# A change to a kernel

A Trainium2 kernel in Tile. Each change is traced through the code before it is run; then its result is given, and at the end why.

## The inputs

From the reference program:

~~~python
D_MODEL = 1024
BATCH = 1
SEQ = 1024
DEPTH = 2
DEC_BATCH = 1
DEC_SEQ = 64
PAST_LEN = 512
CHUNK = 64
N_MIXERS = 2
N_ATTN_LAYERS = (DEPTH + 1) // 2
N_SSM_LAYERS = DEPTH // 2
N_HEADS = 16
N_KV_HEADS = 4
HEAD_DIM = D_MODEL // N_HEADS
Q_PER_KV = N_HEADS // N_KV_HEADS
QKV_DIM = (N_HEADS + 2 * N_KV_HEADS) * HEAD_DIM
ROT_DIM = HEAD_DIM // 4
ROPE_THETA = 500000.0
WINDOW = 128
BAND_CHUNKS = WINDOW // CHUNK
GROUP_SIZE = 16
N_GROUPS = D_MODEL // GROUP_SIZE
STATE_DIM = 64
D_FF = 2816
CONV_WIDTH = 3
NORM_EPS = 1e-6
NEG_INF = -1e30
kernel_name = 'swa_sink_s5_convffn_stream_step'
_drawn_inputs = setup_inputs
def setup_inputs(seed: int = 0) -> dict:
    key = jax.random.key(seed)
    ks = iter(jax.random.split(key, 40))
    f32 = jnp.float32
    def nrm(shape, scale=1.0):
        return jax.random.normal(next(ks), shape, f32) * scale
    na, ns = N_ATTN_LAYERS, N_SSM_LAYERS
    win_rows = min(WINDOW, PAST_LEN)
    lam_im = jnp.pi * jnp.arange(STATE_DIM, dtype=f32)[None, None, :] + nrm((ns, N_GROUPS, STATE_DIM), 0.01)
    return {
        'x_prompt': nrm((BATCH, SEQ, D_MODEL)),
        'x_sample': nrm((DEC_BATCH, DEC_SEQ, D_MODEL)),
        'cache_k': nrm((na, DEC_BATCH, win_rows, N_KV_HEADS, HEAD_DIM)),
        'cache_v': nrm((na, DEC_BATCH, win_rows, N_KV_HEADS, HEAD_DIM)),
        'state_ssm_re': nrm((ns, DEC_BATCH, N_GROUPS, STATE_DIM), 0.5),
        'state_ssm_im': nrm((ns, DEC_BATCH, N_GROUPS, STATE_DIM), 0.5),
        'cache_conv': nrm((DEPTH, DEC_BATCH, CONV_WIDTH - 1, 2 * D_FF)),
        'g_pre_mix': 1.0 + nrm((DEPTH, D_MODEL), 0.05),
        'g_post_mix': 1.0 + nrm((DEPTH, D_MODEL), 0.05),
        'g_pre_ffn': 1.0 + nrm((DEPTH, D_MODEL), 0.05),
        'g_post_ffn': 1.0 + nrm((DEPTH, D_MODEL), 0.05),
        'w_qkv': nrm((na, D_MODEL, QKV_DIM), D_MODEL ** -0.5),
        'b_qkv': nrm((na, QKV_DIM), 0.02),
        'attn_sinks': nrm((na, N_HEADS), 0.5),
        'w_o': nrm((na, D_MODEL, D_MODEL), D_MODEL ** -0.5),
        'b_o': nrm((na, D_MODEL), 0.02),
        'ssm_lam_re': -0.5 + nrm((ns, N_GROUPS, STATE_DIM), 0.01),
        'ssm_lam_im': lam_im,
        'ssm_log_dt': jax.random.uniform(next(ks), (ns, N_GROUPS), f32, math.log(1e-3), math.log(1e-1)),
        'ssm_b_re': nrm((ns, N_GROUPS, STATE_DIM, GROUP_SIZE), (2 * GROUP_SIZE) ** -0.5),
        'ssm_b_im': nrm((ns, N_GROUPS, STATE_DIM, GROUP_SIZE), (2 * GROUP_SIZE) ** -0.5),
        'ssm_c_re': nrm((ns, N_GROUPS, GROUP_SIZE, STATE_DIM), (2 * STATE_DIM) ** -0.5),
        'ssm_c_im': nrm((ns, N_GROUPS, GROUP_SIZE, STATE_DIM), (2 * STATE_DIM) ** -0.5),
        'ssm_d': nrm((ns, D_MODEL)),
        'w_glu': nrm((ns, D_MODEL, 2 * D_MODEL), D_MODEL ** -0.5),
        'b_glu': nrm((ns, 2 * D_MODEL), 0.02),
        'w_up': nrm((DEPTH, D_MODEL, 2 * D_FF), D_MODEL ** -0.5),
        'conv_w': nrm((DEPTH, CONV_WIDTH, 2 * D_FF), CONV_WIDTH ** -0.5),
        'conv_b': nrm((DEPTH, 2 * D_FF), 0.02),
        'w_down': nrm((DEPTH, D_FF, D_MODEL), D_FF ** -0.5),
    }
def setup_inputs(seed=0):
    import zlib
    import numpy as np
    out = dict(_drawn_inputs(seed))
    spreads = {}
    factors = {'attn_sinks': 8.0, 'ssm_lam_re': 15.91, 'b_glu': 3.101}
    for name, (base, spread) in spreads.items():
        noise = np.random.default_rng([zlib.crc32(name.encode()), seed]).standard_normal(out[name].shape)
        drawn = base * np.exp(spread * noise) if base else spread * noise
        out[name] = jnp.asarray(drawn.astype(out[name].dtype))
    for name, factor in factors.items():
        out[name] = (out[name] * factor).astype(out[name].dtype)
    return out
~~~

## The kernel

This version passes the check below. Parts that the changes do not touch are left out, as marked.

~~~python
import math
from contextlib import ExitStack, contextmanager
import concourse.bass as bass
import concourse.tile as tile
from concourse import mybir
from concourse._compat import with_exitstack
F32 = mybir.dt.float32
F32R = mybir.dt.float32r
I32 = mybir.dt.int32
AF = mybir.ActivationFunctionType
ALU = mybir.AluOpType
AX = mybir.AxisListType
P = 128
D = 1024
KD = 8
SEQ, DEC, PAST = 1024, 64, 512
T = SEQ + DEC
BLK = [(0, 384), (384, 384), (768, 320)]
DFF = 2816
KF = DFF // P
MAGIC = 0x5F3759DF
AHEAD = 2
LOW = 1500
NC_ = 137
OKT, OBC, OCC, OSN, PRM = 138, 266, 394, 522, 660
HALVES = ((slice(0, 64), slice(64, 128)), (slice(64, 128), slice(0, 64)))
class Core:
    def __init__(self, ctx, tc, a):
        self.ctx, self.tc, self.nc, self.a = ctx, tc, tc.nc, a
        nc = self.nc
        pool = lambda n, **k: ctx.enter_context(tc.tile_pool(name=n, bufs=1, **k))
        self.ready, self.wsrc = [], [("w_qk", 8), ("w_qk", 0), ("w_qk", 1), ("w_v", 0), ("w_v", 1)] + [("w_qk", m) for m in (2, 3, 9, 4, 5, 6, 7)]
        self.wsrc += [("w_o", m) for m in range(KD)]
        for i in range(2):
            for c in range(KF // 2 + 1):
                up = [("w_up", i, m + e) for m in (2 * c, 2 * c + 1) for e in (0, KF)] if c < KF // 2 else []
                down = [("w_down", i, 2 * c - 2 + e) for e in range(2)] if c > 0 else []
                k = 2 if c < KF // 2 - 1 else 4
                self.wsrc += up[:k] + down + up[k:] + [None] * (k == 4 and c < KF // 2)
            if i == 0:
                self.wsrc.append(None)
                self.wsrc += [("w_glu", m + e) for m in range(KD) for e in (0, KD)]
        self.const = pool("const")
        self.wts = pool("wts")
# ... lines 45 to 48 left out
        self.ps = pool("ps", space=bass.MemoryType.PSUM)
        self.dram = pool("dr", space=bass.MemoryType.DRAM)
        jp = self.col_minus_row()
        self.ident = self.const.tile([P, P], F32, name="ident")
        nc.vector.tensor_scalar(self.ident, jp, 0.0, None, op0=ALU.is_equal)
        self.ones = self.const.tile([P, 1], F32, name="ones")
        nc.vector.memset(self.ones, 1.0 / D)
        self.eps = self.const.tile([P, 1], F32, name="eps")
        nc.vector.memset(self.eps, 1e-6)
        pp = a["pp"]
        self.pp = self.const.tile([P, pp.shape[1]], F32, name="ppt")
        nc.sync.dma_start(self.pp, pp)
        self.nsnk = self.const.tile([P, 8], F32, name="nsnk")
        nc.vector.tensor_scalar(self.nsnk, self.pp[:, PPO["snk"]:PPO["snk"] + 8], -1.0, None, op0=ALU.mult)
    def col_minus_row(self):
        jp = self.t4([P, P], "jp", I32)
        self.nc.gpsimd.iota(jp, pattern=[[1, P]], base=0, channel_multiplier=-1)
        return jp
    def bt(self, pool, b, name, dt=F32):
        n = BLK[b][1]
        if b < 2:
            return pool.tile([P, KD, n], dt, name=name, tag=pool.name + "A", bufs=4 if pool is self.blk else 2)
        return pool.tile([P, KD, n], dt, name=name, tag=pool.name + "B", bufs=2 if pool is self.blk else 1)
    def t4(self, shape, name, dt=F32):
        return self.tmp.tile(shape, dt, name=name, tag="t4", bufs=5)
    def big(self, shape, name, dt=F32R):
        return self.wts.tile(shape, dt, name=name, tag="big", bufs=6)
    def order(self, x, first):
        dep = mybir.DependencyInfo(mybir.DependencyClass.NoSync, mybir.DependencyReason.DATA)
        self.tc.add_manual_dep(x.ins, first.ins.name, dep, reason="order")
    @contextmanager
    def later(self, n):
        p = self.tc.cur_priority
        self.tc.cur_priority = p + n
        yield
        self.tc.cur_priority = p
    @contextmanager
    def boundary(self, nsq=2):
        self.nsq = nsq
        with self.tc.tile_pool(name="bd", bufs=1) as self.bd:
            yield
    def n2(self, n, name):
        return self.bd.tile([P, 2, n], F32, name=name, bufs=self.nsq if name == "sqa" else 2)
    def pt(self, shape, name):
        return self.prep.tile(shape, F32, name=name, tag="pt", bufs=2)
    def mm_ps(self, name="mm"):
        return self.ps.tile([P, 512], F32, name=name, tag="mm", bufs=6)
    def sm_ps(self, name, i):
        return self.ps.tile([P, 512], F32, name=name, tag=f"sm{i}", bufs=1)
    @staticmethod
    def staged(units, beside=()):
        live = []
        beside = iter(beside)
        for u in units + [None] * 8:
            if u is not None:
                live.append(u)
            for v in list(reversed(live)):
                if next(v, StopIteration) is StopIteration:
                    live.remove(v)
            next(beside, None)
        for _ in beside:
            pass
    @staticmethod
    def tail_order(n, k):
        return [(m, b) for m in range(n - k) for b in range(3)] + [(m, b) for b in range(3) for m in range(n - k, n)]
    def unit(self, src):
        self.load_ahead(1 + AHEAD)
        x, w = self.ready.pop(0)
        assert x is src or x == src, "order of use"
        return w
    def load_ahead(self, n):
        while len(self.wsrc) and len(self.ready) < n and self.wsrc[0] is not None:
            x = self.wsrc.pop(0)
            self.ready.append((x, self.load_unit(x)))
    def load_unit(self, src):
        nc = self.nc
        ap = self.a[src[0]]
        for i in src[1:]:
            ap = ap[i]
        raw = self.wts.tile([P, D], F32, name="raw", bufs=2)
        nc.sync.dma_start(raw, ap)
        if src[0] == "w_down" and src[2] >= KF - 2:
            w = self.blk.tile([P, 2, D], F32R, name="whl", tag="blkB", bufs=2)
        else:
            w = self.big([P, 2, D], "whl")
        nc.scalar.activation(w[:, 0], raw, AF.Copy)
        nc.vector.tensor_sub(w[:, 1], raw, w[:, 0].bitcast(F32))
        return w
    def mm3(self, out, w, sl, xh, xl, start, stop):
        nc = self.nc
        nc.tensor.matmul(out, w[:, 0, sl], xl, start=start, stop=False)
        nc.tensor.matmul(out, w[:, 0, sl], xh, start=False, stop=False)
        nc.tensor.matmul(out, w[:, 1, sl], xh, start=False, stop=stop)
    def rstd(self, src, n, tag, root, extra=False, bcast=True, first=False, alt=None, pe=False):
        nc = self.nc
        cuts = [(c, min(c + P, n)) for c in range(0, n, P)] + ([(n - P, n)] if extra else [])
        nt = len(cuts)
        st = [self.mm_ps("st")[:, 0:1] for _ in cuts] if pe else None
        acc = None
        for q in range(4):
            sq = self.n2(n, tag)
            xq = src[:, 2 * q:2 * q + 2]
            if first:
                nc.gpsimd.tensor_mul(sq, xq, xq)
            else:
                nc.scalar.activation(sq, xq, AF.Square)
            if pe:
                self.summed = nc.vector.tensor_add(sq[:, 0], sq[:, 0], sq[:, 1])
                for (c, e), o in zip(cuts, st):
                    nc.tensor.matmul(o[:e - c], sq[:, 0, c:e], self.ones, start=q == 0, stop=q == 3)
            elif q:
                nc.vector.tensor_add(acc, acc, sq)
            else:
                acc = sq
        pr = self.sm_ps("pr", int(tag == "sqb") if alt is None else alt)
        if not pe:
            self.summed = nc.vector.tensor_add(acc[:, 0], acc[:, 0], acc[:, 1])
            st = [pr[:, 384 + i:385 + i] for i in range(nt)]
            for (c, e), o in zip(cuts, st):
                nc.tensor.matmul(o[:e - c], acc[:, 0, c:e], self.ones, start=True, stop=True)
        v = self.small.tile([P, 4, 4], F32, name="nv" + tag, bufs=3)
        x, hx, r, t = (v[:, i, :nt] for i in range(4))
        w = n % P
        if pe:
            parts = [(slice(0, e - c), slice(i, i + 1), st[i][:e - c]) for i, (c, e) in enumerate(cuts)]
        else:
            parts = [(slice(0, u), slice(i, j), pr[:u, 384 + i:384 + j])
                     for u, i, j in ((P, 0, n // P), (w, n // P, n // P + 1), (P, n // P + 1, nt)) if u and j > i and j <= nt]
        if w:
            nc.vector.memset(v, 1.0)
        for p, c, o in parts:
            if root:
                nc.scalar.activation(x[p, c], o, AF.Sqrt, bias=self.eps[p])
                nc.vector.tensor_scalar(hx[p, c], o, 1e-6, -0.5, op0=ALU.add, op1=ALU.mult)
            else:
                nc.vector.tensor_scalar(x[p, c], o, 1e-6, None, op0=ALU.add)
        if root:
            nc.vector.reciprocal(r, x)
            self.refine(r, t, hx)
        else:
            self.inv_root(x, hx, r, t)
        for i, (c, e) in enumerate(cuts[:(n + P - 1) // P] if bcast else []):
            w = e - c
            nc.tensor.transpose(pr[:, c:e], r[:w, i:i + 1].to_broadcast([w, P]), self.ident[:w, :w])
        return pr, r
    def refine(self, r, t, hx):
        nc = self.nc
        nc.vector.tensor_mul(t, r, r)
        nc.vector.tensor_mul(t, t, hx)
        nc.vector.scalar_tensor_tensor(r, t, 1.5, r, op0=ALU.add, op1=ALU.mult)
    def inv_root(self, x, hx, r, t):
        nc = self.nc
        ri = r.bitcast(I32)
        nc.vector.tensor_scalar(ri, x.bitcast(I32), 1, None, op0=ALU.logical_shift_right)
        nc.vector.tensor_scalar(hx, x, -0.5, None, op0=ALU.mult)
        nc.vector.tensor_scalar(ri, ri, -1.0, float(MAGIC), op0=ALU.mult, op1=ALU.add)
        for _ in range(3):
            self.refine(r, t, hx)
    def pre_norm(self, xt, b, g, rb, root=True, extra=None):
        nc = self.nc
        t0, n = BLK[b]
        hh, hl = self.bt(self.blk, b, "hh", F32R), self.bt(self.blk, b, "hl", F32R)
        for k in range(KD):
            gk = g[:, k:k + 1]
            nc.scalar.activation(hh[:, k], xt[:, k], AF.Copy, scale=gk)
            nc.vector.scalar_tensor_tensor(hl[:, k], xt[:, k], gk, hh[:, k].bitcast(F32), op0=ALU.mult, op1=ALU.subtract)
        pr, r = self.rstd(xt, n, "sqb", root, bool(extra), first=extra is not None)
        nc.scalar.activation(rb[:, t0:t0 + n], pr[:, :n], AF.Copy)
        return hh, hl, r
    def post_norm(self, y, b, g, xsrc, root, roomy, out=None):
        nc = self.nc
        n = BLK[b][1]
        if out is not None:
            x = self.blk.tile([P, KD, n], F32, name="xl", tag="blkA", bufs=4)
            xs = [x[:, q:q + 2] for q in range(0, KD, 2)]
        else:
            xs = [self.t4([P, 2, n], "xl") if roomy else self.n2(n, "xl") for _ in range(4)]
        for q in range(4):
            nc.sync.dma_start(xs[q], xsrc[:, 2 * q:2 * q + 2])
        pr, _ = self.rstd(y, n, "sqa", root, alt=b % 2 if out is not None or roomy else None)
        def apply(yields=None):
            for q in range(4):
                for k in range(2 * q, 2 * q + 2):
                    x = nc.vector.scalar_tensor_tensor(y[:, k], y[:, k], g[:, k:k + 1], pr[:, :n], op0=ALU.mult, op1=ALU.mult)
                    if yields is not None and k == 4:
                        self.order(x, yields)
                (nc.vector if q % 2 else nc.gpsimd).tensor_add(y[:, 2 * q:2 * q + 2], y[:, 2 * q:2 * q + 2], xs[q])
                if out is not None:
                    nc.sync.dma_start(out[:, 2 * q:2 * q + 2], y[:, 2 * q:2 * q + 2])
        return apply
    def ffn(self, i, h, rb, after, side=None):
        nc, tc, a = self.nc, self.tc, self.a
# ... lines 241 to 244 left out
        cst = self.small.tile([P, 44, 2, 2], F32, name="cst", bufs=1)
        def up_start(m):
            w = self.unit(("w_up", i, m))
            u = self.t4([P, T + 4], "u")
            nc.vector.memset(u[:, 0:2], 0.0)
            c0 = off["cc"] + (i * 44 + m) * 2
            nc.vector.tensor_copy(u[:, SEQ + 2:SEQ + 4], self.pp[:, c0:c0 + 2])
            return w, u
        def up_block(w, u, b):
            t0, n = BLK[b]
            ps = self.mm_ps()
            for k in range(KD):
                self.mm3(ps[:, :n], w, slice(k * P, (k + 1) * P), h[b][0][:, k], h[b][1][:, k], k == 0, k == KD - 1)
            np_ = min(n, SEQ - t0)
            nc.vector.tensor_mul(u[:, t0 + 2:t0 + 2 + np_], rb[:, t0:t0 + np_], ps[:, :np_])
            if np_ < n:
                nc.vector.tensor_mul(u[:, SEQ + 4:], rb[:, SEQ:], ps[:, np_:n])
        def up_tile(m):
            if m in first:
                w, u = first.pop(m)
            else:
                w, u = up_start(m)
                for b in range(3):
                    up_block(w, u, b)
            nc.vector.tensor_copy(cst[:, m], bass.AP(tensor=u.tensor, offset=u[:, SEQ:SEQ + 2].offset,
                                                     ap=[u.ap[0], [T + 2 - SEQ, 2], [1, 2]]))
            t = self.t4([P, T + 2], "t")
            nc.scalar.activation(t, u[:, 0:T + 2], AF.Identity, bias=cb(m), scale=cw(0, m))
            nc.vector.scalar_tensor_tensor(t, u[:, 1:T + 3], cw(1, m), t, op0=ALU.mult, op1=ALU.add)
            nc.vector.scalar_tensor_tensor(t, u[:, 2:T + 4], cw(2, m), t, op0=ALU.mult, op1=ALU.add)
            return t
        def g_tile(f):
            ta = up_tile(f)
            nc.scalar.activation(ta, ta, AF.Gelu_apprx_tanh)
            tb = up_tile(KF + f)
            nc.vector.tensor_mul(ta[:, :SEQ], ta[:, :SEQ], tb[:, :SEQ])
            nc.vector.tensor_mul(ta[:, SEQ + 2:], ta[:, SEQ + 2:], tb[:, SEQ + 2:])
            gp = self.big([P, 2, T], "g")
            for s, d, n in ((0, 0, SEQ), (SEQ + 2, SEQ, DEC)):
                nc.scalar.activation(gp[:, 0, d:d + n], ta[:, s:s + n], AF.Copy)
                nc.vector.tensor_sub(gp[:, 1, d:d + n], ta[:, s:s + n], gp[:, 0, d:d + n].bitcast(F32))
            return gp
        def down(pairs, last):
            ws = [[self.unit(("w_down", i, 2 * c + k)) for k in range(2)] for c, _ in pairs]
            def part(b, js):
                t0, n = BLK[b]
                start = pairs[0][0] == 0
                if start:
                    y[b] = self.bt(self.yp, b, "y")
                src = [(ws[j][k], pairs[j][1][k]) for j in js for k in range(2)]
                for m in range(KD):
                    ps = self.mm_ps()
                    for w, x in src:
                        self.mm3(ps[:, :n], w, slice(m * P, (m + 1) * P), x[:, 0, t0:t0 + n], x[:, 1, t0:t0 + n],
                                 w is src[0][0], w is src[-1][0])
                    if start:
                        nc.scalar.activation(y[b][:, m], ps[:, :n], AF.Copy)
                    else:
                        nc.vector.tensor_add(y[b][:, m], y[b][:, m], ps[:, :n])
            for b in range(3):
                for js in ([range(len(pairs))] if b else [[j] for j in range(len(pairs))]):
                    part(b, js)
                if last:
                    after(b, y[b])
        first = {m: up_start(m) for m in (0, KF, 1)}
        for b in range(3):
            for w, u in first.values():
                up_block(w, u, b)
        prev = None
        for c in range(KF // 2):
            gs = []
            f_ = 2 * c
            for k in range(2):
                gs.append(g_tile(2 * c + k))
                if prev is not None and k == 0 and c < KF // 2 - 1:
                    down([(c - 1, prev)], False)
                for _ in range(1 if f_ + k < 3 else 2):
                    if side is not None:
                        with self.later(LOW):
                            next(side, None)
            prev, prev2 = gs, prev
        nc.gpsimd.dma_start(a["o_conv"][i], cst.rearrange("p m s j -> p (m s j)"))
        if side is not None:
            for _ in side:
                pass
        self.wsrc.pop(0)
        self.load_ahead(2 + AHEAD)
        with self.boundary(3):
            down([(KF // 2 - 2, prev2), (KF // 2 - 1, prev)], True)
    def attention(self, h, rb, after):
        nc, tc, a = self.nc, self.tc, self.a
        off = PPO
        with tc.tile_pool(name="at", bufs=1) as ap:
            kT = ap.tile([P, 2, T + P], F32, name="kT")
            vt = ap.tile([P, 10, 2 * P], F32, name="vt")
            cs = self.big([P, 2, T], "cs", F32)
            bv = self.t4([P, 2 * P], "bv")
            nc.gpsimd.dma_start(cs, a["rope"])
            nc.gpsimd.dma_start(bv, a["b_v"].to_broadcast([P, 2 * P]))
            nc.gpsimd.dma_start(kT[:, :, T:], a["cache_k"])
            nc.gpsimd.dma_start(vt[:, 9], a["cache_v"])
            swap = [i + 8 if i < 8 else i - 8 if i < 16 else i for i in range(32)]
            q = [None] * 3
            def rope_tile(m, dst, ps_of=self.mm_ps):
                w = self.unit(("w_qk", m))
                for b, (t0, n) in enumerate(BLK):
                    ps = ps_of()
                    for k in range(KD):
                        self.mm3(ps[:, :n], w, slice(k * P, (k + 1) * P), h[b][0][:, k], h[b][1][:, k], k == 0, k == KD - 1)
                    x = self.t4([P, 2, n], "rx")
                    bc = off["bqkv"] + m
                    nc.vector.tensor_mul(x[:, 0], rb[:, t0:t0 + n], ps[:, :n])
                    nc.scalar.activation(x[:, 0], x[:, 0], AF.Identity, bias=self.pp[:, bc:bc + 1])
                    nc.vector.stream_shuffle(x[:, 1], x[:, 0], swap)
                    nc.gpsimd.tensor_mul(x[:, 1], x[:, 1], cs[:, 1, t0:t0 + n])
                    nc.vector.tensor_mul(x[:, 0], x[:, 0], cs[:, 0, t0:t0 + n])
                    nc.vector.tensor_add(dst(b), x[:, 0], x[:, 1])
                    yield
# ... lines 363 to 370 left out
            for tt in range(9):
                b = min(tt // 3, 2)
                o = tt * P - BLK[b][0] if tt < 8 else BLK[2][1] - P
                ps = self.mm_ps()
                for k in range(KD):
                    w, s = wv[k // 4], slice((k % 4) * 256, (k % 4) * 256 + 256)
                    hh, hl = h[b][0][:, k, o:o + P], h[b][1][:, k, o:o + P]
                    nc.tensor.matmul(ps[:, :256], hl, w[:, 0, s], start=k == 0, stop=False)
                    nc.tensor.matmul(ps[:, :256], hh, w[:, 0, s], start=False, stop=False)
                    nc.tensor.matmul(ps[:, :256], hh, w[:, 1, s], start=False, stop=k == KD - 1)
                i = tt - 3 * b if tt < 8 else 3
                nc.vector.scalar_tensor_tensor(vt[:, tt], ps[:, :256], h[b][2][:, i:i + 1], bv, op0=ALU.mult, op1=ALU.add)
# ... lines 383 to 390 left out
            def scores(c, p):
                b = min(c // 6, 2)
                t0 = c * 64 - BLK[b][0]
                odd = c == 16 or c % 2 == 1
                nk = 64 * min(c + 1, 3) if c < 16 else 192
# ... lines 396 to 403 left out
                qb = qbs[c % len(qbs)]
                nc.vector.tensor_copy(qb[:64, :, 0], q[b][:64, p * 4:p * 4 + 4, t0:t0 + 64])
                nc.vector.tensor_copy(qb[64:, :, 1], q[b][64:, p * 4:p * 4 + 4, t0:t0 + 64])
                bg = self.big([P, 2, D], "ptT", F32)
                pt = bg[:, 0].rearrange("q (j e k) -> q j e k", j=4, e=4)
# ... lines 409 to 416 left out
                s4 = self.small.tile([P, 5, 4], F32, name="s4", bufs=3)
                mx, nm, sm, es, rr = (s4[:, i] for i in range(5))
                sps = []
                for jj in range(2):
                    ps = self.mm_ps("sps")[:, :2 * nk].rearrange("q (j k) -> q j k", j=2)
                    for j in range(2):
                        nc.tensor.matmul(ps[:, j], qb[:, 2 * jj + j].rearrange("d a q -> d (a q)"), kT[:, p, k0:k0 + nk],
                                         start=True, stop=True)
                    nc.vector.tensor_reduce(mx[:, 2 * jj:2 * jj + 2], ps, axis=AX.X, op=ALU.max)
                    sps.append(ps)
# ... lines 427 to 439 left out
                for i in range(first, 2):
                    ps = self.mm_ps("tps")
                    for j in range(4):
                        nc.tensor.transpose(ps[:, j * P:(j + 1) * P], pt[:, j, 2 * i:2 * i + 2].rearrange("q e k -> q (e k)"),
                                            self.ident)
                    nc.scalar.activation(tT[:, i], ps, AF.Copy)
                yield
                po = self.sm_ps("po", 0)
                for e in range(2):
                    for i in range(first, 2):
                        nc.tensor.matmul(po[64 * e:64 * e + 64, :256],
                                         vt[:, tiles[i], (2 * p + e) * 64:(2 * p + e) * 64 + 64],
                                         tT[:, i].rearrange("k (j a q) -> k a j q", j=4, a=2)[:, e], start=i == first, stop=i == 1)
                pr = po[:, :256].rearrange("d (j q) -> d j q", j=4)
                if p == 0:
                    nc.vector.tensor_copy(q[b][:, 0:4, t0:t0 + 64], pr)
                else:
                    oo = [x[:, 4:8, t0:t0 + 64] for x in oh[b]]
                    nc.scalar.activation(oo[0], pr, AF.Copy)
                    nc.vector.tensor_sub(oo[1], pr, oo[0].bitcast(F32))
            def rest():
                other = lambda: self.sm_ps("gq", 1)
                yield from k_tile(1, other)
                for m in range(4, 8):
                    yield from q_tile(m, other)
            def half():
                for j in range(2):
                    w = self.unit(("w_o", j))
                    for m in range(2 * j, 2 * j + 2):
                        for b, (t0, n) in enumerate(BLK):
                            ps = self.sm_ps("go", 1)
                            for k in range(4):
                                o = (m % 2) * 512 + k * P
                                self.mm3(ps[:, :n], w, slice(o, o + P), oh[b][0][:, k], oh[b][1][:, k], k == 0, k == 3)
                            nc.scalar.activation(q[b][:, m], ps[:, :n], AF.Identity, bias=bo(m))
                            yield
# ... lines 476 to 479 left out
            def whole(m, b, ps):
                t0, n = BLK[b]
                i = 2 + m // 2 if m < 4 else m
                if i not in ws:
                    ws[i] = self.unit(("w_o", i))
                for k in range(4, KD) if m < 4 else range(KD):
                    o = (m % 2) * 512 + k * P - 512 if m < 4 else k * P
                    self.mm3(ps[:, :n], ws[i], slice(o, o + P), oh[b][0][:, k], oh[b][1][:, k], k == 4 * (m < 4), k == KD - 1)
                if m < 4:
                    nc.vector.tensor_add(q[b][:, m], q[b][:, m], ps[:, :n])
                else:
                    nc.scalar.activation(q[b][:, m], ps[:, :n], AF.Identity, bias=bo(m))
# ... lines 492 to 509 left out
        with self.boundary():
            for m, b in self.tail_order(KD, 4):
                if m >= 4 or b >= 1:
                    whole(m, b, self.mm_ps())
                if m == KD - 1:
                    after(b, q[b])
    def ssm_setup(self):
        nc, a = self.nc, self.a
        NG = 64
        self.prm = self.dram.tile([P, NG, PRM], F32, name="prm")
        self.kd = self.dram.tile([NG * 32, 15, 16], F32, name="kd")
        self.sd = self.dram.tile([P, NG, 2, 16], F32, name="sd")
        self.cf = self.const.tile([P, 5, NG], F32, name="cf")
        self.sg = self.const.tile([P, 2], F32, name="sg")
        nc.vector.memset(self.sg[:64, 0:1], -1.0)
        nc.vector.memset(self.sg[64:, 0:1], 1.0)
        nc.vector.memset(self.sg[:64, 1:2], 1.0)
        nc.vector.memset(self.sg[64:, 1:2], -1.0)
    def ssm_small(self):
        nc, a = self.nc, self.a
        V = nc.vector
        NG = 64
        ta = self.prep.tile([P, 4, 2, 138], F32, name="tab").rearrange("p a b c -> p (a b c)")[:, :12 * NG].rearrange("p (a g) -> p a g", a=12)
        tb = self.prep.tile([P, 4, P], F32, name="t2").rearrange("p a b -> p (a b)")[:, :4 * NG].rearrange("p (a g) -> p a g", a=4)
# ... lines 534 to 538 left out
        MUL, ADD, SUB = ALU.mult, ALU.add, ALU.subtract
        def exp(out, x):
            big = 12582912.0 + 127.0
            ts(T1, x, 1.4426950408889634, MUL, big, ADD)
            ts(T2, T1, big, SUB)
            V.scalar_tensor_tensor(T3, T2, -0.693145751953125, x, op0=MUL, op1=ADD)
            V.scalar_tensor_tensor(T3, T2, -1.42860677e-6, T3, op0=MUL, op1=ADD)
            V.tensor_scalar(T1.bitcast(I32), T1.bitcast(I32), 23, None, op0=ALU.logical_shift_left)
            ts(T2, T3, 1.0 / 40320, MUL)
            for k in range(7, 0, -1):
                V.scalar_tensor_tensor(T2, T2, 1.0 / math.factorial(k), T3, op0=ADD, op1=MUL)
            V.scalar_tensor_tensor(out, T2, 1.0, T1, op0=ADD, op1=MUL)
# ... lines 551 to 574 left out
        pr, pi = pw
# ... lines 576 to 620 left out
    def ssm_chunk(self, q):
        nc, a = self.nc, self.a
        G, V = nc.gpsimd, nc.vector
# ... lines 624 to 630 left out
        bc = self.prep.tile([P, 4, 144], F32, name="bc", bufs=1)
        pw = self.prep.tile([P, 4, 2, 16], F32, name="pw")
# ... lines 633 to 638 left out
        t2 = self.prep.tile([P, 4, P], F32, name="t2")
# ... lines 640 to 658 left out
        for e in range(4):
            r = slice(32 * e, 32 * e + 32)
            nc.tensor.matmul(kps[r, 0:16], bb[:, e], ca[:, e], start=True, stop=True)
            nc.tensor.matmul(kps[r, 16:P], bb[:, e], v4(pp)[:, e].rearrange("p i t -> p t i")[:, 0:7], start=True, stop=True)
        kt = self.prep.tile([P, P + 16], F32, name="kt")
        dm = kt[:, P:]
        for e in range(4):
            r = slice(32 * e, 32 * e + 32)
            nc.vector.tensor_mul(dm[r], bc[r, e, 64:80], self.ident[r, 32 * e:32 * e + 16])
        nc.vector.tensor_copy(kt[:, 16:P], kps[:, 16:P])
        nc.vector.tensor_add(kt[:, 0:16], dm, kps[:, 0:16])
        nc.sync.dma_start(self.kd[g0 * 32:g0 * 32 + P, 7:].rearrange("j t i -> j (t i)"), kt[:, 0:P])
        w = t1[:, 1]
        for s in range(8):
            ws = v4(w)[:, :, :, s]
            pk = lambda i: pw[:, :, i, 7 - s:8 - s].to_broadcast([P, 4, 16])
            V.tensor_mul(ws, bb[:, :, :16], pk(0))
            V.tensor_mul(v4(tmp)[:, :, :, s], b2, pk(1))
        V.tensor_add(w, w, tmp)
        wps = self.sm_ps("wps", 1)
        for e in range(4):
            nc.tensor.transpose(wps[:, e * P:e * P + P], w[:, e], self.ident)
        b3 = self.pt([P, 4, P], "b3")
        nc.scalar.activation(b3, wps.rearrange("p (g n) -> p g n", g=4), AF.Copy)
        nc.sync.dma_start(self.prm[:, gs, OBC:OBC + P], b3)
        tab = self.prep.tile([P, 4, 2, 138], F32, name="tab")
# ... lines 685 to 688 left out
        for m in range(7):
            n = 1 << m
            lo, hi = slice(1, n + 1), slice(n + 1, 2 * n + 1)
            pc, psn = (pw[:, :, i, 9 + m:10 + m].to_broadcast([P, 4, n]) for i in range(2))
            tt = t2[:, :, 0:n]
            G.tensor_mul(c[:, :, hi], c[:, :, lo], pc)
# ... lines 695 to 702 left out
    def ssm_toeplitz(self, q):
        nc = self.nc
        tl, tp = self.pt([P, 8, P], "tl"), self.pt([P, 8, P], "tp")
        kd = self.kd
        for s in range(8):
            src = bass.AP(tensor=kd.tensor, offset=kd[8 * q * 32:8 * q * 32 + 1, 7 - s].offset, ap=[[240, 16], [7680, 8], [1, P]])
            dst = tl.rearrange("(j s) g f -> j s g f", s=8)[:, s]
            nc.sync.dma_start(dst, src)
        nc.scalar.activation(tp.rearrange("p g (i t) -> p g i t", i=16), tl.rearrange("p g (t i) -> p g i t", i=16), AF.Copy)
        nc.sync.dma_start(self.prm[:, 8 * q:8 * q + 8, OKT:OKT + P], tp)
    def ssm_prep(self):
        self.prep_ctx = self.tc.tile_pool(name="prep", bufs=1)
# ... lines 715 to 725 left out
    def ssm_bounce(self, xt, b, g):
        nc = self.nc
        t0, n = BLK[b]
        segs = [(0, n, 48 * b)] if b < 2 else [(0, 256, 96), (256, 320, 129)]
        if b == 0:
            self.hw = {}
            self.hd = self.dram.tile([D, 8, NC_], F32, name="hd")
            self.xs = [self.blk.tile([P, 2, 8, NC_], F32, name="xs", tag="blkA", bufs=4) for _ in range(4)]
# ... lines 734 to 744 left out
    def ssm_norm(self, xt, b):
        nc = self.nc
        n = BLK[b][1]
        ps, r = self.rstd(xt, n, "sqb", True, bcast=False, alt=1 - b % 2, pe=b == 2)
        if b == 0:
            jp = self.col_minus_row()
# ... lines 751 to 761 left out
        for i in range(nt):
            w = min(P, n - i * P)
            nc.vector.tensor_scalar(ex[:w, 16 * i:16 * i + w // 8], self.dsel[:w, :w // 8], r[:w, i:i + 1], None, op0=ALU.mult)
            nc.tensor.matmul(ps[:, 16 * i:16 * i + w // 8], self.lsel[:w], ex[:w, 16 * i:16 * i + w // 8], start=True, stop=True)
        if b < 2:
            nc.scalar.activation(self.rs[:, 48 * b:48 * b + 48], ps[:, :48], AF.Copy)
# ... lines 768 to 770 left out
    def ssm_load(self, q):
        nc = self.nc
        u = self.yp.tile([P, 16, NC_], F32, name="U", tag="ypB" if q == 2 else "ypA", bufs=1 if q == 2 else 2)
        for k in range(2):
            uk = u[:, 8 * k:8 * k + 8]
            self.last_u = nc.sync.dma_start(uk, self.hd[(2 * q + k) * P:(2 * q + k) * P + P].rearrange("(g j) s c -> (j s) g c", j=16))
            nc.vector.tensor_mul(uk, uk, self.rs[:, None, :].to_broadcast([P, 8, NC_]))
        return u
    def ssm_pm(self, q):
        nc = self.nc
        t = self.big([P, 2 * PRM + 276], "pm", F32)
        pm, rd = t[:, :2 * PRM].rearrange("p (g c) -> p g c", g=2), t[:, 2 * PRM:]
        lo, hi = slice(0, 64), slice(64, 128)
        nc.sync.dma_start(pm[lo, :, :OSN], self.prm[lo, 2 * q:2 * q + 2, :OSN])
        nc.sync.dma_start(pm[hi, :, OKT:PRM], self.prm[hi, 2 * q:2 * q + 2, OKT:])
        nc.scalar.activation(pm[hi, :, :OKT], pm[lo, :, :OKT], AF.Copy)
        nc.scalar.activation(pm[lo, :, OSN:PRM], pm[hi, :, OSN:PRM], AF.Copy, scale=-1.0)
        for e in range(2):
            nc.scalar.activation(rd[:, 138 * e:138 * e + 138], self.mask, AF.Copy, scale=self.cf[:, 4, 2 * q + e:2 * q + e + 1])
        return pm, rd
    def ssm(self, after):
        nc, tc, a = self.nc, self.tc, self.a
        off = PPO
        yd = self.dram.tile([D, 8, NC_], F32, name="yd")
        zh, zl = [None] * 3, [None] * 3
        with tc.tile_pool(name="ss", bufs=1) as sp:
            us = [self.ssm_load(0)]
            if True:
                self.order(self.hw[2], self.last_u)
            us.append(self.ssm_load(1))
            self.order(self.spill(), self.last_u)
            us.append(self.ssm_load(2))
            U = lambda g: us[g // 16][:, g % 16]
            h0 = sp.tile([P, 64], F32, name="h0")
            nc.gpsimd.dma_start(h0, a["s_h0"])
            fin = sp.tile([P, 2, 64, 2], F32, name="fin")
            ys = [None]
            self.mask = sp.tile([P, 138], F32, name="mask")
# ... lines 809 to 811 left out
            def batch(q):
# ... lines 813 to 821 left out
                for e in range(2):
                    nc.tensor.matmul(v2(p1)[:, e], pm[:, e, OBC:OBC + P], U(2 * q + e), start=True, stop=True)
                wk = sp.tile([P, 3, 2, 138], F32, name="wk", bufs=5)
                A, t, G = (wk[:, i] for i in range(3))
# ... lines 826 to 837 left out
                for o, g_ in enumerate((gc, gs)):
                    x = g_[:, :, 128:138]
                    nc.scalar.copy(fin[:, o, 2 * q:2 * q + 2], bass.AP(tensor=x.tensor, offset=x.offset, ap=[x.ap[0], [138, 2], [9, 2]]))
                yield
                p3 = self.mm_ps("p3")
                for e in range(2):
                    nc.tensor.matmul(v2(p3)[:, e], pm[:, e, OKT:OKT + P], U(2 * q + e), start=True, stop=False)
                    nc.tensor.matmul(v2(p3)[:, e], pm[:, e, OCC:OCC + P], gc[:, e, 0:NC_], start=False, stop=False)
                    nc.tensor.matmul(v2(p3)[:, e], pm[:, e, OCC:OCC + P], gs[:, e, 0:NC_], start=False, stop=True)
                if q % 4 == 0:
                    ys[0] = self.t4([P, 8, NC_], "ys")
                nc.scalar.activation(ys[0][:, 2 * (q % 4):2 * (q % 4) + 2], v2(p3), AF.Copy)
                if q % 4 == 3:
                    kt = q // 4
                    nc.scalar.dma_start(yd[kt * P:kt * P + P].rearrange("(g i) t c -> (i t) g c", i=16), ys[0])
                    yf = self.t4([P, 8, NC_], "yf")
                    nc.sync.dma_start(yf, yd[kt * P:kt * P + P])
                    z = self.t4([P, T], "z")
                    yv = yf.rearrange("p t c -> p c t")
                    nc.scalar.activation(z[:, 0:SEQ].rearrange("p (c t) -> p c t", t=8), yv[:, 0:128], AF.Gelu_apprx_tanh)
                    nc.scalar.activation(z[:, SEQ:].rearrange("p (c t) -> p c t", t=8), yv[:, 129:137], AF.Gelu_apprx_tanh)
                    for b, (t0, n) in enumerate(BLK):
                        if kt == 0:
                            zh[b], zl[b] = self.bt(self.blk, b, "zh", F32R), self.bt(self.blk, b, "zl", F32R)
                        nc.scalar.activation(zh[b][:, kt], z[:, t0:t0 + n], AF.Copy)
                        nc.vector.tensor_sub(zl[b][:, kt], z[:, t0:t0 + n], zh[b][:, kt].bitcast(F32))
            self.staged([batch(q) for q in range(32)])
            fo = sp.tile([P, P], F32, name="fo")
            nc.vector.tensor_add(fo, fin[:, 0].rearrange("p g s -> p (g s)"), fin[:, 1].rearrange("p g s -> p (g s)"))
            nc.gpsimd.dma_start(a["o_st"], fo)
        y = [None] * 3
        ws = {}
        with self.boundary():
            for m, b in self.tail_order(KD, 2):
                t0, n = BLK[b]
                if m not in ws:
                    ws[m] = self.unit(("w_glu", m)), self.unit(("w_glu", m + KD))
                wa, wb = ws[m]
                if m == 0:
                    y[b] = self.bt(self.yp, b, "y")
                pa, pb = self.mm_ps("pa"), self.mm_ps("pb")
                for ps, w in ((pb, wb), (pa, wa)):
                    for k in range(KD):
                        self.mm3(ps[:, :n], w, slice(k * P, (k + 1) * P), zh[b][:, k], zl[b][:, k], k == 0, k == KD - 1)
                sg = self.t4([P, n], "sg")
                bg = off["bglu"] + m
                nc.scalar.activation(sg, pb[:, :n], AF.Sigmoid, bias=self.pp[:, bg + 8:bg + 9])
                nc.vector.scalar_tensor_tensor(y[b][:, m], pa[:, :n], self.pp[:, bg:bg + 1], sg, op0=ALU.add, op1=ALU.mult)
                if m == KD - 1:
                    after(b, y[b])
PPO = {}
def pp_layout():
    o = 0
    for n, w in (("g", 64), ("snk", 8), ("bqkv", 10), ("bo", 8), ("bglu", 16), ("cw", 2 * 3 * 44), ("cb", 88), ("cc", 176)):
        PPO[n] = o
        o += w
    return o
PPW = pp_layout()
def host_inputs(z):
    import numpy as np
    f = lambda v: np.asarray(v)
    col = lambda v: np.ascontiguousarray(v.reshape(-1, P).T)
    x = np.concatenate([f(z["x_prompt"])[0], f(z["x_sample"])[0]], 0)
    out = {"x": np.ascontiguousarray(x.T.reshape(KD, P, T).transpose(1, 0, 2))}
    g = [col(f(z[n])[i]) for i in range(2) for n in ("g_pre_mix", "g_post_mix", "g_pre_ffn", "g_post_ffn")]
    cc = f(z["cache_conv"])[:, 0]
# ... lines 904 to 909 left out
    out["pp"] = np.concatenate(parts, 1)
    out["w_up"] = np.ascontiguousarray(f(z["w_up"]).reshape(2, KD, P, 44, P).transpose(0, 3, 2, 1, 4)).reshape(2, 44, P, D)
    out["w_down"] = f(z["w_down"]).reshape(2, KF, P, D)
    unit = lambda w: np.ascontiguousarray(w.reshape(KD, P, -1, P).transpose(2, 1, 0, 3)).reshape(-1, P, D)
    wq = f(z["w_qkv"])[0]
    out["w_qk"] = unit(wq[:, qk])
# ... lines 916 to 939 left out
    out["rope"] = rope.reshape(P, 2, T)
    return out
OUTS = {"o_y": (P, KD, T), "o_conv": (2, P, 176), "o_kp": (P, 2, P), "o_ks": (P, 2, P), "o_vp": (P, 256), "o_vs": (P, 256), "o_st": (P, P)}
def build(tc, a):
    nc = tc.nc
    with ExitStack() as ctx:
        c = Core(ctx, tc, a)
        g = lambda j: c.pp[:, PPO["g"] + j * 8:PPO["g"] + j * 8 + 8]
        cols = lambda v: [v[:, :, t0:t0 + n] for t0, n in BLK]
        xin = cols(a["x"])
        xd = [c.dram.tile([P, KD, T], F32, name=f"x{i}") for i in range(3)]
# ... lines 951 to 962 left out
        def then(post, xs, xo, pre):
            nxt = [None] * 3
            rb, ys, todo = [], [], []
            def f(b, y):
                ys.append(y)
                todo.append((b, c.post_norm(y, b, g(post), xs[b], post != 5, post == 3, xo[b] if pre is None else None)))
                if b == 1 and pre in (None, 4):
                    return
                while todo:
                    d, apply = todo.pop(0)
                    apply(c.summed if d == 1 and todo else None)
                    if pre is not None:
                        done(d)
            def done(b):
                if pre == 4:
                    c.ssm_bounce(ys[b], b, g(pre))
                    if b == 2:
                        for d in range(3):
                            c.ssm_norm(ys[d], d)
                        c.spill = lambda: nc.sync.dma_start(xo[2], ys[2])
                        return
                nc.sync.dma_start(xo[b], ys[b])
                if pre != 4 and b:
                    second(b - 1)
                    if b == 2:
                        second(2)
            def second(b):
                if b == 0:
                    rb.append(c.t4([P, T], "rb"))
                nxt[b] = c.pre_norm(ys[b], b, g(pre), rb[0], pre != 6)
            return f, nxt, rb
        f, n1, r1 = then(1, xin, cols(xd[0]), 2)
        c.attention(h, rb, f)
# ... lines 996 to 1001 left out
def kernel(**inputs):
# ... lines 1003 to 1005 left out
    arr = host_inputs(inputs)
    nc = _bacc.Bacc("TRN2", target_bir_lowering=False, num_devices=1)
    a = {k: nc.dram_tensor("in_" + k, v.shape, F32, kind="ExternalInput").ap() for k, v in arr.items()}
    for k, s in OUTS.items():
        a[k] = nc.dram_tensor("out_" + k, s, F32, kind="ExternalOutput").ap()
    with tile.TileContext(nc, schedule_with_timeline_sim=True) as tc:
        build(tc, a)
    r = _run(nc, [{"in_" + k: v for k, v in arr.items()}], core_ids=[0]).results[0]
# ... lines 1014 to 1017 left out
    cv = r["out_o_conv"].reshape(2, P, 44, 2, 2).transpose(3, 0, 4, 2, 1).reshape(2, 2, 1, 2, 5632)
    return (y[None, :SEQ], y[None, SEQ:], kk("out_o_kp"), vv("out_o_vp"), kk("out_o_ks"), vv("out_o_vs"),
            st(0, 0), st(1, 0), st(0, 1), st(1, 1), cv[0], cv[1])
~~~

## The check

Each version is built for the chip and then run in the instruction-level simulator with its race detector on. The run must end, and the outputs must be finite and agree with the reference within bounds. A version can fail by a data race, a semaphore race, a deadlock, NaN or inf, wrong values, a read of memory that it has not written, or a refusal by the build. The simulator fills memory that was never written with NaN and refuses most reads of bytes that still belong to an earlier tile. Tile gives a tile its slot at its first write; tiles of one tag take their slots in the order in which the code first writes them, while other ready work may be reordered; a deadlock over slots is found when the kernel is built.

## Change 1, to the kernel above

~~~diff
--- before.py
+++ after.py
@@ -136,9 +136,10 @@
         return w
     def mm3(self, out, w, sl, xh, xl, start, stop):
         nc = self.nc
-        nc.tensor.matmul(out, w[:, 0, sl], xl, start=start, stop=False)
+        x = nc.tensor.matmul(out, w[:, 0, sl], xl, start=start, stop=False)
         nc.tensor.matmul(out, w[:, 0, sl], xh, start=False, stop=False)
         nc.tensor.matmul(out, w[:, 1, sl], xh, start=False, stop=stop)
+        return x
     def rstd(self, src, n, tag, root, extra=False, bcast=True, first=False, alt=None, pe=False):
         nc = self.nc
         cuts = [(c, min(c + P, n)) for c in range(0, n, P)] + ([(n - P, n)] if extra else [])
@@ -165,7 +166,7 @@
             self.summed = nc.vector.tensor_add(acc[:, 0], acc[:, 0], acc[:, 1])
             st = [pr[:, 384 + i:385 + i] for i in range(nt)]
             for (c, e), o in zip(cuts, st):
-                nc.tensor.matmul(o[:e - c], acc[:, 0, c:e], self.ones, start=True, stop=True)
+                self.last_mm = nc.tensor.matmul(o[:e - c], acc[:, 0, c:e], self.ones, start=True, stop=True)
         v = self.small.tile([P, 4, 4], F32, name="nv" + tag, bufs=3)
         x, hx, r, t = (v[:, i, :nt] for i in range(4))
         w = n % P
@@ -189,7 +190,7 @@
             self.inv_root(x, hx, r, t)
         for i, (c, e) in enumerate(cuts[:(n + P - 1) // P] if bcast else []):
             w = e - c
-            nc.tensor.transpose(pr[:, c:e], r[:w, i:i + 1].to_broadcast([w, P]), self.ident[:w, :w])
+            self.last_tr = nc.tensor.transpose(pr[:, c:e], r[:w, i:i + 1].to_broadcast([w, P]), self.ident[:w, :w])
         return pr, r
     def refine(self, r, t, hx):
         nc = self.nc
@@ -286,7 +287,7 @@
             return gp
         def down(pairs, last):
             ws = [[self.unit(("w_down", i, 2 * c + k)) for k in range(2)] for c, _ in pairs]
-            def part(b, js):
+            def part(b, js, wait={}):
                 t0, n = BLK[b]
                 start = pairs[0][0] == 0
                 if start:
@@ -295,17 +296,21 @@
                 for m in range(KD):
                     ps = self.mm_ps()
                     for w, x in src:
-                        self.mm3(ps[:, :n], w, slice(m * P, (m + 1) * P), x[:, 0, t0:t0 + n], x[:, 1, t0:t0 + n],
-                                 w is src[0][0], w is src[-1][0])
+                        i = self.mm3(ps[:, :n], w, slice(m * P, (m + 1) * P), x[:, 0, t0:t0 + n], x[:, 1, t0:t0 + n],
+                                     w is src[0][0], w is src[-1][0])
+                        if w is src[0][0] and m in wait:
+                            self.order(i, wait[m])
                     if start:
                         nc.scalar.activation(y[b][:, m], ps[:, :n], AF.Copy)
                     else:
                         nc.vector.tensor_add(y[b][:, m], y[b][:, m], ps[:, :n])
+            wait = {}
             for b in range(3):
                 for js in ([range(len(pairs))] if b else [[j] for j in range(len(pairs))]):
-                    part(b, js)
+                    part(b, js, wait)
                 if last:
                     after(b, y[b])
+                    wait = {3: self.last_mm}
         first = {m: up_start(m) for m in (0, KF, 1)}
         for b in range(3):
             for w, u in first.values():
@@ -868,7 +873,7 @@
         y = [None] * 3
         ws = {}
         with self.boundary():
-            for m, b in self.tail_order(KD, 2):
+            for m, b in self.tail_order(KD, 3):
                 t0, n = BLK[b]
                 if m not in ws:
                     ws[m] = self.unit(("w_glu", m)), self.unit(("w_glu", m + KD))
~~~

### Trace

1. The diff, hunk by hunk.
- `mm3` now keeps the object of its first matmul in `x` and returns it. The three matmuls are unchanged.
- `rstd`, non-`pe` branch: each statistics matmul into `pr[:, 384 + i]` is also stored in `self.last_mm`.
- `rstd`, broadcast loop: each transpose is also stored in `self.last_tr`.
- `down`/`part`: new argument `wait={}`, a local `i`, and `self.order(i, wait[m])` on the first `mm3` of m = 3. `wait` is set after each `after` when `last` holds. It touches PE order, with tag `mm`, `sm0`/`sm1` and `sqa` nearby.
- `ssm`: `tail_order(KD, 2)` becomes `tail_order(KD, 3)`. It touches tag `big` (6 slots), `raw` (2), `mm` (6), `t4` (5) and the order of the GLU tiles.

2. Does the name `i` in `part` damage the layer index? `part` assigns `i`, so `i` is local to `part`. The layer index is read in `ws = [[self.unit(("w_down", i, 2 * c + k)) ...` in the body of `down`, outside `part`. Inside `part` the only reads are `self.order(i, wait[m])`, straight after the assignment. No other caller of `mm3` on the printed lines takes its result. The scoping is sound.

3. Is the default `{}` ever changed? `part` only tests `m in wait` and indexes it. `down` rebinds its own `wait` to a new dict. For `last=False` it stays `{}`, so no edge is made.

4. Which instruction is `self.last_mm`? The last `down` of each ffn:
- b = 0: `wait` is `{}` and two calls of `part` run, j = 0 then j = 1. Then `after(0, y[0])` runs `post_norm`, which calls `rstd(y, n, "sqa", root, alt=...)` with `pe` false. With n = 384 there are three cuts, and `last_mm` is the third statistics matmul of block 0.
- The rest of `f(0)` runs `apply`. For `pre == 4` it also runs `ssm_bounce`, whose end is left out; its printed arguments show no call of `rstd`. For `pre is None`, `done` is skipped.
- b = 1: `src` has four units. At m = 3 the first matmul gets an edge to block 0's `last_mm`. `after(1)` runs `post_norm` and returns before `apply`, so `last_mm` is block 1's.
- b = 2: m = 3 gets an edge to block 1's `last_mm`. The dict set after block 2 is never used.

The attribute exists before its first read, since `rstd` has just run in `after`.

5. Direction of the edge. `order(x, first)` passes `x.ins` and `first.ins.name`; the existing use `self.order(x, yields)` with `yields` being `c.summed` makes x follow the earlier add. Here x is the later matmul and `first` the earlier one. Both are on TensorE. A NoSync edge carries no semaphore and is there only for ordering, so no data rests on it; the data edges through `y[b]` and `ps` are still derived from accesses.

6. Can the edge close a cycle? `last_mm` of block 0 needs `acc`, four Squares of `y[0]`, the `pr` slot and `sqa` slots. `boundary(3)` gives three `sqa` slots: acc holds one and the other squares are freed by their adds. `y[0]` needs block 0's matmuls, written earlier. `pr` is `sm0` for block 0 when `out is not None or roomy`, which holds for both ffn calls (post 3 and the last post), and `sm1` for block 1.
   Earlier `sm` users are, in the first ffn, the side work, drained by `for _ in side` before this `down`, and in both the `pr` tiles of earlier norms; they may be issued late but precede it in the code. Nothing here waits for block 1's m = 3.
   Block 1: its `pr` stays live until `apply(1)` in `f(2)`, but block 2 uses `sm0`, freed by `apply(0)`. Its statistics need `y[1]` and `sqa` slots, the old acc being freed by block 0's `last_mm`. The `xl` loads may wait for slots, yet `rstd` does not read them. No cycle appears.

7. PSUM slots around the edge. Block 1's m = 0..2 take three `mm` tiles, each released by its `tensor_add` into `y[1]`; block 0's statistics go into `pr`, not `mm`. Thus PE can reach `last_mm` with no `mm` slot at all.
   Is an accumulation group upset? The edge is on the `start` matmul of an `mm` tile in its own bank, and `pr` has another bank. A `first_mm` clears only its own bank, as the Trainium skill's PSUM page states.

8. `last_tr` is stored and never read; with `bcast=False` it is simply not updated.

9. `tail_order(8, 3)`: m = 0..4 each with b = 0, 1, 2; then b = 0 with m = 5, 6, 7; b = 1 the same; b = 2 the same. All 24 pairs occur once. `y[b]` is made at m = 0, and `after(b, y[b])` comes at m = 7, after m = 0..6 of that b. The order of `unit` calls is still m ascending: 5, 13, 6, 14, 7, 15, matching `self.wsrc`, so the assert holds.

10. Slots of `big`. Number the GLU units 0..15 in order. Each `unit` call for index j loads through j + 2.
- m = 0, middle trip m = 2: two units live and two ahead, four.
- m = 5, b = 0: indices 10, 11 in use; 12, 13 ahead.
- m = 6: 10..13 in use; 14, 15 ahead: six slots.
- m = 7: the call for 14 loads 16, which is `("w_up", 1, 0)`; that for 15 loads 17. Indices 10..15 are all needed until b = 2, so the tag wants eight slots and has six.

Index 16 must wait for index 10 or 11, whose last readers are in (m = 5, b = 2), written later in the code. Is this a deadlock?

11. Follow the wait. Index 16's first write is the ACT Copy into `w[:, 0]`. Slots are given at first write in tag order, and other ready work may pass it. Before (5, 2) comes: matmuls with 10..15, all holding slots already; `sg` in `t4`; sigmoid on ACT; `after(0)` and `after(1)`. Those use `n2`, `pr`, `small`, `t4` for `rb`, and `hh`/`hl` in `blkA`. None is a `big` tile. So (5, 2) never needs index 16 or anything behind it in the tag, and indices 10 and 11 are released; indices 16 and 17 then take their slots.

12. `raw`: 16 and 17 take its two slots after 14 and 15 are converted. Indices 14 and 15 take the slots of indices 8 and 9, freed at (4, 2), already past. The next `raw` request is in the next ffn's `unit`. The raw DMAs for 16 and 17 are ready before the stall, so the `xl` loads and stores on the sync queue are not caught behind them.

13. A sevenfold demand already occurs at ffn's inner `down`: prev's two g tiles, the new g, two down weights and two ahead make seven against six, resolved by the same reordering. That agrees with step 11.

14. `blkA`: `zh`/`zl` of blocks 0 and 1 fill four slots. `hh[0]` comes in `second(0)` at b = 1, after `zh[0]`'s last read at (7, 0); `hh[1]` and `hh[2]` come at b = 2, after (7, 1) and (7, 2). The change does not move those last reads. `pa`/`pb` remain two `mm` tiles per pair, drained before reuse.

15. Values: each sum keeps its order of additions; only tiles move. The riskiest new access is the ACT write of index 16, waiting for a slot released later in the code; what closes it is that nothing up to (5, 2) needs index 16 or 17. The left-out lines of `ssm_bounce` and `ffn` are not relied on for a fault. The forecast is that the check passes, with a slot deadlock as the remaining risk.

Verdict before the run: it passes the check (chance of passing: 87 in 100).

### Result

The version passed the check.

## Why change 1 passed

A near version deadlocked:

~~~text
DeadlockException: Deadlock detected!
Tile xl_14931 (needed by I-14935, InstDMACopy from kernel.py::227) is waiting for a slot of tag 'xl' (without tag= or offset=, a tile's tag is its name) of pool 'bd' (bufs=2); all of that tag's slots are held by xl_14929, xl_14930.
Tile raw_14866 (needed by I-14867, InstDMACopy from kernel.py::129) is waiting for a slot of tag 'raw' (without tag= or offset=, a tile's tag is its name) of pool 'wts' (bufs=2); all of that tag's slots are held by raw_14803, raw_14808.
[cut]
~~~

From that version to this one (the hunks that bear on the fault; 5 others are left out):

~~~diff
--- before.py
+++ after.py
@@ -869,5 +874,5 @@
         ws = {}
         with self.boundary():
-            for m, b in self.tail_order(KD, 4):
+            for m, b in self.tail_order(KD, 3):
                 t0, n = BLK[b]
                 if m not in ws:
~~~

The change could most easily have broken in the GLU tail. There every `w_glu` unit of the last m values is still needed when b = 2 is written. With `self.tail_order(KD, 3)` these are m = 5, 6, 7, two units each, indices 10 to 15. That is six units, and `big` has `bufs=6`. Indices 16 and 17, fetched ahead by `self.load_ahead(1 + AHEAD)`, may wait. No GLU matmul reads them, and (m = 5, b = 2) frees their slots.

The near version has `self.tail_order(KD, 4)`. There m = 4 to 7 need indices 8 to 15, eight units in six slots. Unit 14 needs a slot that unit 8 or 9 gives up only at (4, 2), yet (7, 0) needs unit 14, and its `pa` and `pb` tiles of tag `mm` come before those of (4, 2), so (4, 2) cannot pass it.

The message fits. Two `raw` tiles are held, likely those of units 14 and 15, whose copies into `big` cannot start, and a third `raw`, likely for unit 16, waits. The `xl` wait is likely a consequence: `post_norm` without `roomy` draws four `xl` from two slots, and these are freed only after `y[0]` is complete.

The edges from `self.order(i, wait[m])` lie in `down`, not in this loop. The slot counts come from the code, and the held slots from the message.

The trace in hindsight. Steps 10 and 11 decided it: six units are live at the tail, and the two loads beyond them are needed by nothing before (5, 2). Step 12 adds that `raw` is free for units 16 and 17 once 14 and 15 are converted, which is just what the near version lacks. Recounted, the tail's indices, the eight tiles wanted and the seven of step 13 hold.



The pass settles for the build the absence of a cycle in step 6. It does not settle the direction of the order edge, which step 5 took from the existing use: no data rests on that edge. Step 6 leaned on left-out lines of `build` for the last post, and step 4 on those of `ssm_bounce`. Nothing here was run on a chip.

To carry over. When a change lengthens the tail of a loop that reuses weights across blocks, count the weight tiles still needed by the last block against the tag's slots, and separate them from prefetched tiles that nothing in the tail reads.
